# A change to a kernel

A Trainium2 kernel in Tile. Each change is traced through the code before it is run; then its result is given, and at the end why.

## The inputs

From the reference program:

~~~python
D_MODEL = 1024
BATCH = 1
SEQ = 512
DEPTH = 2
CTX_LEN = 256
GRID_W = 64
N_MIXERS = 3
N_MOD = 9
D_FF = 2816
NORM_EPS = 1e-6
S5_GROUP = 16
S5_GROUPS = D_MODEL // S5_GROUP
S5_STATE = 64
S5_BLOCK = 128
S5_DT_MIN = 1e-3
S5_DT_MAX = 1e-1
GLA_HEADS = 4
GLA_DK = D_MODEL // 2 // GLA_HEADS
GLA_DV = D_MODEL // GLA_HEADS
GLA_RANK = 16
GLA_TAU = 16.0
HGRN_DK = 128
HGRN_HEADS = D_MODEL // HGRN_DK
HGRN_DV = D_MODEL // HGRN_HEADS
LIN_CHUNK = 64
N_S5 = len(range(0, DEPTH, N_MIXERS))
N_GLA = len(range(1, DEPTH, N_MIXERS))
N_HGRN = len(range(2, DEPTH, N_MIXERS))
F32 = jnp.float32
kernel_name = 'hybrid_s5_gla_hgrn2_prefix_trunk'
~~~

The reference program's inputs, by name, type and shape:

~~~text
x: float32 [1, 512, 1024]
c: float32 [1, 1024]
ctx: float32 [1, 256, 1024]
c_ctx: float32 [1024]
ada_w: float32 [2, 1024, 9216]
ada_b: float32 [2, 9216]
norm_w: float32 [2, 3, 1024]
ffn_w_in: float32 [2, 2, 1024, 5632]
ffn_w_out: float32 [2, 2, 2816, 1024]
s5_a_re: float32 [1, 2, 64, 64]
s5_a_im: float32 [1, 2, 64, 64]
s5_log_step: float32 [1, 2, 64]
s5_b_re: float32 [1, 2, 64, 64, 16]
s5_b_im: float32 [1, 2, 64, 64, 16]
s5_c_re: float32 [1, 2, 64, 16, 64]
s5_c_im: float32 [1, 2, 64, 16, 64]
s5_d: float32 [1, 1024]
s5_w_glu: float32 [1, 1024, 2048]
s5_b_glu: float32 [1, 2048]
gla_w_in: float32 [1, 1024, 3104]
gla_w_gate: float32 [1, 2, 16, 512]
gla_b_gate: float32 [1, 2, 512]
gla_norm_w: float32 [1, 256]
gla_w_out: float32 [1, 1024, 1024]
hgrn_w_in: float32 [0, 1024, 5120]
hgrn_lb_logits: float32 [2, 2, 1024]
hgrn_norm_w: float32 [0, 128]
hgrn_w_out: float32 [0, 1024, 1024]
final_norm_w: float32 [1024]
~~~

## The kernel

This version passes the check below. Parts that the changes do not touch are left out, as marked.

~~~python
import math
from contextlib import ExitStack
import concourse.bass as bass
import concourse.tile as tile
from concourse import mybir
from concourse.masks import make_identity
F32 = mybir.dt.float32
F32R = mybir.dt.float32r
AF = mybir.ActivationFunctionType
ALU = mybir.AluOpType
PSUM = bass.MemoryType.PSUM
DRAM = bass.MemoryType.DRAM
P = 128
D = 1024
KT = D // P
SEQ = 512
CTX = 256
TOK = SEQ + CTX
# ... lines 19 to 27 left out
class Core:
    def __init__(self, tc, stack):
        self.tc = tc
        self.nc = tc.nc
        nc = self.nc
        self.const = stack.enter_context(tc.tile_pool(name="const", bufs=1))
        self.wp = stack.enter_context(tc.tile_pool(name="wp", bufs=1))
        self.ps = stack.enter_context(tc.tile_pool(name="ps", bufs=1, space=PSUM))
        self.tmp = stack.enter_context(tc.tile_pool(name="tmp", bufs=1))
        self.queue = []
        self.ones = self.const.tile([P, P], F32, name="ones")
        nc.vector.memset(self.ones, 1.0)
        self.eps = self.const.tile([P, 1], F32, name="eps")
        nc.vector.memset(self.eps, EPS)
        self.xT = self.const.tile([P, KT, TOK], F32, name="xT")
        self.hp = stack.enter_context(tc.tile_pool(name="hp", bufs=1))
        self.ident = self.const.tile([P, P], F32, name="ident")
        make_identity(nc, self.ident)
        self.nspare = 0
        self.nslot = [0, 0]
        self.more, self.nmore = None, 0
    def bank(self, name="bank"):
        return self.ps.tile([P, 512], F32, tag="bank", name=name, bufs=6)
    def aux(self, name="aux"):
        return self.ps.tile([P, 512], F32, tag="aux", name=name, bufs=2)
# ... lines 53 to 68 left out
    def slot(self, hi, dtype=F32R):
# ... lines 70 to 74 left out
        return self.wp.tile([P, UNIT], dtype, tag=t, name=t, bufs=5)
    def raw(self):
        return self.wp.tile([P, UNIT], F32, tag="wraw", name="wraw", bufs=4)
# ... lines 78 to 100 left out
    def squares(self, s, e):
        nc = self.nc
        n = e - s
        acc = self.tmp.tile([P, 384], F32, tag="ssq", name="ssq", bufs=2)[:, :n]
        nc.scalar.activation(acc, self.xT[:, 0, s:e], AF.Square)
        for k in range(1, KT):
            sq = self.tmp.tile([P, 384], F32, tag="nt", name="sq", bufs=2)[:, :n]
# ... lines 108 to 110 left out
    def rstd(self, parts, count=D, scale=1.0):
# ... lines 112 to 119 left out
        v, y, z = (self.tmp.tile([P, 4], F32, tag=f"rs{i}", name="rs", bufs=2)[:, :nt] for i in range(3))
# ... lines 121 to 137 left out
    def norm(self, s, e, sc, sh, put, steps=0, gap=3):
# ... lines 139 to 143 left out
        def rest(y):
            r = self.spread(y)
            for k in range(KT):
                t = self.tmp.tile([P, 384], F32, tag="nt", name="nt", bufs=2)
# ... lines 148 to 163 left out
    def ffn(self, tokens, first, parts, last, gate, w_in, w_out, mids_pool, fill=lambda: (), after=None, early=0):
# ... lines 165 to 183 left out
        def hidden(j, w, s, e, k_outer):
# ... lines 185 to 193 left out
            sg = self.tmp.tile([P, 512], F32, tag="sg", name="sg", bufs=2)[:, :e - s]
            mh, ml = mids[j]
            nc.scalar.activation(sg, banks[0][:, :e - s], AF.Silu)
            nc.vector.tensor_mul(sg, sg, banks[1][:, :e - s])
            nc.scalar.copy(out=mh[:, o], in_=sg)
            nc.vector.tensor_tensor(out=ml[:, o], in0=sg, in1=mh[:, o].bitcast(F32), op=ALU.subtract)
# ... lines 200 to 215 left out
        todo = list(fill())
# ... lines 217 to 248 left out
class Mods:
    def __init__(self, core, ins):
        self.c, self.ins = core, ins
        nc, const = core.nc, core.const
        names = [("c_ctx", 8), ("c", 8), ("norm_w", 48), ("final_norm_w", 8), ("s5_b_glu", 16),
                 ("gla_b_gate", 8), ("gla_norm_w", 2)]
        rows = sum(n for _, n in names)
        self.cols = const.tile([P, rows + 144], F32, name="cols")
        at, self.at = 0, {}
        raw = core.tmp.tile([P, P], F32, tag="sg", name="colraw", bufs=2)
        for name, n in names:
            ap = ins[name]
            flat = ap if len(ap.shape) == 1 else ap.rearrange(" ".join("abcd"[:len(ap.shape)]) + " -> (" + " ".join("abcd"[:len(ap.shape)]) + ")")
            core.dma(raw[at:at + n, :], flat.rearrange("(n p) -> n p", p=P))
            self.at[name] = at
            at += n
        b = core.aux()
        nc.tensor.transpose(b[:, :rows], raw[:rows, :], core.ident[:rows, :rows])
        nc.vector.tensor_copy(out=self.cols[:, :rows], in_=b[:, :rows])
        for l in range(2):
            raw = core.tmp.tile([P, P], F32, tag="sg", name="colraw", bufs=2)
            core.dma(raw[:72, :], ins["ada_b"][l].rearrange("(n p) -> n p", p=P))
            b = core.aux()
            nc.tensor.transpose(b[:, :72], raw[:72, :], core.ident[:72, :72])
            nc.vector.tensor_copy(out=self.cols[:, rows + 72 * l:rows + 72 * (l + 1)], in_=b[:, :72])
            self.at["ada_b", l] = rows + 72 * l
        self.cs = const.tile([P, 2, KT], F32, name="cs")
        nc.scalar.activation(self.cs.rearrange("p v k -> p (v k)"), self.cols[:, 0:16], AF.Silu)
        self.csr = const.tile([P, 4, KT], F32R, name="csr")
        nc.scalar.copy(out=self.csr[:, 0:2], in_=self.cs)
        nc.vector.tensor_tensor(out=self.csr[:, 2:4], in0=self.cs, in1=self.csr[:, 0:2].bitcast(F32), op=ALU.subtract)
        self.fold = const.tile([4, 2], F32, name="fold")
        nc.vector.tensor_tensor(out=self.fold, in0=core.ident[:4, 0:2], in1=core.ident[:4, 2:4], op=ALU.add)
        self.mod = [const.tile([P, 2, 9, KT], F32, name=f"mod{l}") for l in range(2)]
        self.sc = [[const.tile([P, 2, KT], F32, name=f"sc{l}{i}") for i in range(3)] for l in range(2)]
        self.hg = [[const.tile([P, 2, KT], F32, name=f"hg{l}{i}") for i in range(2)] for l in range(2)]
    def col(self, name, i=0, n=1):
        return self.cols[:, self.at[name] + i:self.at[name] + i + n]
    def load(self, l, m, q, place):
        src = self.ins["ada_w"][l].rearrange("(k p) e -> p k e", p=P)
        ws = []
        for part in range(4):
            w = place().rearrange("p (k e) -> p k e", k=2)
            self.c.dma(w, src[:, 2 * part:2 * part + 2, m * D + q * 512:m * D + (q + 1) * 512])
            ws.append(w)
        return ws
    def block(self, l, m, q, ws=None, split=True):
        c, nc = self.c, self.c.nc
        ws = ws or self.load(l, m, q, c.raw if split else c.spare)
        b = c.bank()
        rows = 4 if split else 2
        for part, w in enumerate(ws):
            ms = [t.rearrange("p (k e) -> p k e", k=2) for t in c.parts(w.rearrange("p k e -> p (k e)"))] if split else [w]
            for k in range(2):
                kt = 2 * part + k
                st = self.csr[:, :, kt] if split else self.cs[:, :, kt]
                for i, mv in enumerate(ms):
                    nc.tensor.matmul(b[:rows], st, mv[:, k], start=(kt == 0 and i == 0),
                                     stop=(kt == KT - 1 and i == len(ms) - 1))
        r = c.tmp.tile([4, 512], F32, tag="sg", name="adar", bufs=2)[:rows]
        nc.scalar.copy(out=r, in_=b[:rows])
        t = c.aux()
        for i in range(4):
            nc.tensor.matmul(t[:, 2 * i:2 * i + 2], r[:, i * P:(i + 1) * P], self.fold[:rows], start=True, stop=True)
        self.columns(l, m, q, t)
    def by_vector(self, l, m, q, pool):
        nc = self.c.nc
        acc = pool.tile([P, 2, 512], F32, tag="adaacc", name="adaacc", bufs=1)
        for part, w in enumerate(self.load(l, m, q, self.c.raw)):
            for v in range(2):
                for k in range(2):
                    col = self.cs[:, v, 2 * part + k:2 * part + k + 1]
                    if part == 0 and k == 0:
                        nc.vector.tensor_scalar(out=acc[:, v], in0=w[:, k], scalar1=col, scalar2=None, op0=ALU.mult)
                    else:
                        nc.vector.scalar_tensor_tensor(out=acc[:, v], in0=w[:, k], scalar=col, in1=acc[:, v],
                                                       op0=ALU.mult, op1=ALU.add)
        t = self.c.aux()
        for i in range(4):
            for v in range(2):
                nc.tensor.matmul(t[:, 2 * i + v:2 * i + v + 1], acc[:, v, i * P:(i + 1) * P], self.c.ones[:, 0:1],
                                 start=True, stop=True)
        self.columns(l, m, q, t)
    def columns(self, l, m, q, t):
        o = m * KT + q * 4
        bias = self.cols[:, self.at["ada_b", l] + o:self.at["ada_b", l] + o + 4]
        self.c.nc.vector.tensor_tensor(out=self.mod[l][:, :, m, q * 4:q * 4 + 4],
                                       in0=t[:, :8].rearrange("p (i v) -> p v i", v=2),
                                       in1=bias.unsqueeze(1).to_broadcast([P, 2, 4]), op=ALU.add)
    def scale(self, l, i, v0=0):
        w = self.col("norm_w", (l * 3 + i) * KT, KT)
        self.c.nc.vector.scalar_tensor_tensor(out=self.sc[l][i][:, v0:], in0=self.mod[l][:, v0:, 3 * i + 1, :],
                                              scalar=1.0, in1=w.unsqueeze(1).to_broadcast([P, 2 - v0, KT]),
                                              op0=ALU.add, op1=ALU.mult)
    def half_gate(self, l, i, v0=0):
        self.c.nc.vector.tensor_scalar(out=self.hg[l][i][:, v0:], in0=self.mod[l][:, v0:, 2 + 6 * i, :], scalar1=0.5,
                                       scalar2=None, op0=ALU.mult)
    def pair(self, t):
        return t[:, 0], t[:, 1]
    def shift(self, l, i):
        return self.mod[l][:, 0, 3 * i], self.mod[l][:, 1, 3 * i]
G5 = 64
C5 = 16
S5P = 64
L5 = 8
N5 = TOK // L5
# ... lines 355 to 362 stand in the diff
        self.T = dram.tile([P, L5, D], F32, name="s5T")
        self.U = dram.tile([KT, P, L5, N5], F32, name="s5U")
        self.Y = dram.tile([KT, P, L5, N5], F32, name="s5Y")
    def small(self, name):
        return self.pool.tile([P, 64], F32, tag="small", name=name, bufs=10)
    def ts(self, out, a, s1, s2, op0, op1=None):
        if op1 is None:
            self.c.nc.vector.tensor_scalar(out=out, in0=a, scalar1=s1, scalar2=None, op0=op0)
        else:
            self.c.nc.vector.tensor_scalar(out=out, in0=a, scalar1=s1, scalar2=s2, op0=op0, op1=op1)
        return out
    def tt(self, out, a, b, op):
        self.c.nc.vector.tensor_tensor(out=out, in0=a, in1=b, op=op)
        return out
    def stt(self, out, a, s, b, op0, op1):
        self.c.nc.vector.scalar_tensor_tensor(out=out, in0=a, scalar=s, in1=b, op0=op0, op1=op1)
        return out
    def round(self, out, a, scale, shift=0.0):
        self.ts(out, a, scale, shift, ALU.mult, ALU.add)
        self.ts(out, out, ROUND, None, ALU.add)
        self.ts(out, out, ROUND, None, ALU.subtract)
        return out
    def horner(self, out, x, coefs):
        self.ts(out, x, coefs[0], None, ALU.mult)
        for c in coefs[1:]:
            self.stt(out, out, c, x, ALU.add, ALU.mult)
        return out
    def exp(self, out, x):
        k, r = self.small("ek"), self.small("er")
        self.ts(r, x, -87.0, 88.0, ALU.max, ALU.min)
        self.round(k, r, 1.4426950408889634)
        self.stt(r, k, -0.693359375, r, ALU.mult, ALU.add)
        self.stt(r, k, 2.12194440e-4, r, ALU.mult, ALU.add)
        self.horner(out, r, [1 / 5040, 1 / 720, 1 / 120, 1 / 24, 1 / 6, 0.5, 1.0])
        self.ts(out, out, 1.0, None, ALU.add)
        self.ts(k, k, 127.0, 8388608.0, ALU.add, ALU.mult)
        ki = self.pool.tile([P, 64], mybir.dt.int32, tag="smalli", name="eki", bufs=1)
        self.c.nc.vector.tensor_copy(out=ki, in_=k)
        self.tt(out, out, ki.bitcast(F32), ALU.mult)
        return out
    def sincos(self, cos, sin, x):
        k, r, q, f = self.small("sk"), self.small("sr"), self.small("sq"), self.small("sf")
        self.round(k, x, 2.0 / math.pi)
        r = self.stt(r, k, -1.5703125, x, ALU.mult, ALU.add)
        for c in (-4.8351287841796875e-4, -3.13855707645416259765625e-7, -6.077100628276710e-11):
            self.stt(r, k, c, r, ALU.mult, ALU.add)
        self.round(f, k, 0.25, -0.375)
        self.stt(q, f, -4.0, k, ALU.mult, ALU.add)
        r2 = self.tt(self.small("sr2"), r, r, ALU.mult)
        sp = self.horner(self.small("ssp"), r2, [1 / 362880, -1 / 5040, 1 / 120, -1 / 6])
        self.stt(sp, sp, 1.0, r, ALU.add, ALU.mult)
        cp = self.horner(self.small("scp"), r2, [-1 / 3628800, 1 / 40320, -1 / 720, 1 / 24, -0.5])
        self.ts(cp, cp, 1.0, None, ALU.add)
        d = self.tt(r2, cp, sp, ALU.subtract)
        odd = self.ts(r, q, 1.0, None, ALU.is_equal)
        q3 = self.ts(f, q, 3.0, None, ALU.is_equal)
        neg = self.tt(k, odd, q3, ALU.add)
        self.tt(neg, neg, d, ALU.mult)
        self.tt(sin, sp, neg, ALU.add)
        self.tt(cos, cp, neg, ALU.subtract)
        two = self.ts(q, q, 2.0, None, ALU.is_equal)
        self.tt(f, f, two, ALU.add)
        self.tt(odd, odd, two, ALU.add)
        self.ts(f, f, -2.0, 1.0, ALU.mult, ALU.add)
        self.ts(odd, odd, -2.0, 1.0, ALU.mult, ALU.add)
        self.tt(sin, sin, f, ALU.mult)
        self.tt(cos, cos, odd, ALU.mult)
    def cmul(self, ore, oim, a, b, t1, t2):
        self.tt(t1, a[1], b[1], ALU.mult)
        self.tt(t2, a[1], b[0], ALU.mult)
        self.tt(ore, a[0], b[0], ALU.mult)
        self.tt(ore, ore, t1, ALU.subtract)
        self.tt(oim, a[0], b[1], ALU.mult)
        self.tt(oim, oim, t2, ALU.add)
    def discretize(self):
        c, nc, pool, ins = self.c, self.c.nc, self.pool, self.ins
        raw = pool.tile([64, 3, P], F32, tag="s5raw", name="s5raw", bufs=1)
        c.dma(raw[:, 0, :], dview(ins["s5_a_re"], 0, [(P, 64), (1, P)]))
        c.dma(raw[:, 1, :], dview(ins["s5_a_im"], 0, [(P, 64), (1, P)]))
        ls = pool.tile([64, 2], F32, tag="s5ls", name="s5ls", bufs=1)
        c.dma(ls, dview(ins["s5_log_step"], 0, [(2, 64), (1, 2)]))
# ... lines 444 to 450 left out
        are, aim, lst = par[:, 0], par[:, 1], par[:, 2]
# ... lines 452 to 481 left out
        self.sa = self.spar.tile([P, 2, 64], F32, tag="s5sa", name="s5sa", bufs=1)
        self.sb = self.spar.tile([P, 2, 64], F32, tag="s5sb", name="s5sb", bufs=1)
# ... lines 484 to 487 left out
    def bcmul(self, out, s0, step, z, kt, vec, conj=False):
        ore, oim = (out[:, part, z].rearrange("p q c s -> p s q c") for part in range(2))
        shape = [P, L5, 4, C5]
        pw = [fview(self.asc, part * 576 + s0 * 64 + z * 32 + 4 * kt, [(64 * step, L5), (1, 4), (0, C5)]) for part in range(2)]
# ... lines 492 to 501 left out
    def prepare(self, kt):
        c, nc, pool, ins = self.c, self.c.nc, self.pool, self.ins
        st = {}
        def load_c():
            cn = pool.tile([P, 2, 2, S5P], F32, tag="s5cn", name="s5cn", bufs=1)
            b0 = pool.tile([P, 2, 2, 4, C5], F32, tag="s5b0", name="s5b0", bufs=1)
            for part, nm in enumerate(("s5_c_re", "s5_c_im")):
                c.dma(cn[:, part], dview(ins[nm], kt * 8 * C5 * S5P, [(S5P, P), (G5 * C5 * S5P, 2), (1, S5P)]))
            for part, nm in enumerate(("s5_b_re", "s5_b_im")):
                for z in range(2):
                    c.dma(b0[:, part, z], dview(ins[nm], (z * G5 + kt * 8) * S5P * C5,
# ... lines 513 to 530 left out
            for z in range(2):
# ... lines 532 to 534 left out
                co = [fview(self.coef, part * 64 + z * 32 + 4 * kt, [(1, 4), (0, C5)]) for part in range(2)]
                self.cmul(bb[:, 0, z], bb[:, 1, z], co, (b0[:, 0, z], b0[:, 1, z]), t1, t2)
            st.update(ct=ct, cb=cb, bb=bb)
        def make_e():
            e = pool.tile([P, 2, 2, 4, C5, L5], F32, tag="s5e", name="s5e", bufs=1)
            self.bcmul(e, 7, -1, 0, kt, st["bb"])
            self.bcmul(e, 0, 1, 1, kt, st["bb"])
            st["e"] = e
        def make_r(part):
# ... lines 544 to 550 left out
            c.store(self.R[kt][part], r.rearrange("p z x -> p (z x)"))
        def make_k():
# ... lines 553 to 562 left out
            for z in range(2):
                c.store(self.K[z, :, kt * P:(kt + 1) * P], k[:, z * P:(z + 1) * P])
        def make_g():
            g = pool.tile([P, 2, 2, 4, C5, L5], F32, tag="s5e", name="s5g", bufs=1)
            self.bcmul(g, 1, 1, 0, kt, st["ct"], conj=True)
            self.bcmul(g, 8, -1, 1, kt, st["ct"], conj=True)
            for part in range(2):
                for h in range(2):
                    for z in range(2):
                        dst = dview(self.O[kt], (z * P + part * 64) * UNIT + h * P, [(UNIT, 64), (2 * P, 4), (1, P)])
                        c.dma(dst, g[64 * h:64 * h + 64, part, z].rearrange("p q c s -> p q (c s)"))
        return [load_c, make_e, lambda: make_r(0), lambda: make_r(1), make_k, make_g]
    def lags(self):
# ... lines 576 to 579 left out
        c.dma(dr, dview(self.ins["s5_d"], 0, [(C5, G5), (1, C5)]))
# ... lines 581 to 601 left out
    def load_u(self, pool, kt, name, bufs=2):
        u = pool.tile([P, 8, N5], F32, tag="u", name=name, bufs=bufs)
        self.c.dma(u, dview(self.U, kt * P * TOK, [(N5, P), (C5 * TOK, 8), (1, N5)]))
# ... lines 605 to 620 left out
    def states(self, tp):
        c, nc = self.c, self.c.nc
        r = c.scratch()
        for kt in range(KT):
            rv = []
            for a in range(2):
                rm = tp.tile([P, UNIT], F32, tag="rm", name="rm", bufs=8)
                c.dma(rm, self.R[kt][a])
                rv.append(rm.rearrange("p (z q x) -> p z q x", z=2, q=4))
            u = self.load_u(tp, kt, "u1")
            for q in range(4):
                b = c.bank()
                for a in range(2):
                    for z in range(2):
                        for g in range(2):
                            nc.tensor.matmul(b[64 * g:64 * g + 64, (a * 2 + z) * N5:(a * 2 + z + 1) * N5],
                                             rv[a][:, z, q, 64 * g:64 * g + 64], u[:, 2 * q + g], start=True, stop=True)
                dst = fview(r, 4 * kt + q, [(32, 4), (128, N5)])
                src = b[:, :4 * N5].rearrange("p (x n) -> p x n", x=4)
                (nc.scalar.copy if q % 2 else nc.vector.tensor_copy)(out=dst, in_=src)
        self.r = r
# ... lines 642 to 658 left out
    def outputs(self, pool):
# ... lines 660 to 663 left out
        for kt in range(KT):
            x = xs[kt % 2]
            u = self.load_u(pool, kt, "u2", 3)
            om = [pool.tile([P, UNIT], F32, tag="om", name="om", bufs=4) for _ in range(2)]
            for z in range(2):
                c.dma(om[z], self.O[kt][z])
            tm = pool.tile([P, L5, P], F32, tag="tm", name="tm", bufs=2)
            c.dma(tm, self.T[:, :, kt * P:(kt + 1) * P])
            tg = pool.tile([P, P, L5], F32, tag="tg", name="tg", bufs=2)
            nc.scalar.copy(out=tg.rearrange("p x i -> p i x"), in_=tm)
            for g in range(2):
                for a in range(2):
                    def move(copy, z, to, at, cnt):
                        src = fview(r, at * 128 + a * 64 + z * 32 + 4 * kt, [(1, 4), (128, cnt)], 64 * g, 64)
# ... lines 678 to 695 left out
            c.store(dview(self.Y, kt * P * TOK, [(N5, P), (C5 * TOK, 8), (1, N5)]), y)
    def glu(self, pool, parts, last, after):
        c, nc, m = self.c, self.c.nc, self.m
        wg = self.ins["s5_w_glu"][0].rearrange("(k p) e -> p k e", p=P)
# ... lines 700 to 710 left out
        def step(j, w, s, e):
# ... lines 712 to 720 left out
            sg = c.tmp.tile([P, 512], F32, tag="sg", name="sg", bufs=2)[:, :n]
            nc.scalar.activation(sg, banks[1][:, :n], AF.Sigmoid, bias=m.col("s5_b_glu", KT + j))
            nc.vector.scalar_tensor_tensor(out=sg, in0=banks[0][:, :n], scalar=m.col("s5_b_glu", j), in1=sg,
                                           op0=ALU.add, op1=ALU.mult)
            for i, a, z in kinds(s, e):
                nc.vector.scalar_tensor_tensor(out=c.xT[:, j, a:z], in0=sg[:, a - s:z - s],
# ... lines 727 to 740 left out
DV = 256
RANK = 16
CH = 128
NCH = SEQ // CH
class GLA:
    def __init__(self, core, mods, ins, keep):
        self.c, self.m, self.ins, self.keep = core, mods, ins, keep
        with core.tc.tile_pool(name="gset", bufs=1) as tp:
            self.constants(core, keep, tp)
    def constants(self, core, keep, tp):
# ... lines 751 to 761 left out
        for k in range(7):
            m = keep.tile([P, P], U8, name=f"gm{k}")
# ... lines 764 to 766 left out
        self.zero = keep.tile([P, 1], F32, name="gz")
        nc.vector.memset(self.zero, 0.0)
    def run(self, pool, pieces, after):
        c, nc, m, ins = self.c, self.c.nc, self.m, self.ins
        win = ins["gla_w_in"][0].rearrange("(k p) e -> p k e", p=P)
        wout = ins["gla_w_out"][0].rearrange("(k p) e -> p k e", p=P)
# ... lines 773 to 775 left out
        H = [dict() for _ in range(HEADS)]
# ... lines 777 to 779 left out
        def fill(n):
            for _ in range(min(n, len(queue))):
                while loaded[0] < min(3, len(queue)):
                    if queue[loaded[0]][0]:
                        queue[loaded[0]][0]()
                    loaded[0] += 1
                queue.pop(0)[1]()
                loaded[0] -= 1
# ... lines 788 to 798 left out
        def weights_q(h):
            H[h]["wq"] = c.weight(win[:, :, h * DK:(h + 1) * DK])
            H[h]["q"] = pool.tile([P, SEQ], F32, tag="gq", name="gq", bufs=2)
# ... lines 802 to 804 left out
        def weights_r(h, t):
            H[h]["wr", t] = c.weight(win[:, :, RO + h * DV + t * P:RO + h * DV + (t + 1) * P])
            if t == 0:
                H[h]["r"] = pool.tile([P, 2, SEQ], F32, tag="gr", name="gr", bufs=2)
# ... lines 809 to 820 left out
        def proj_v(h, t):
            b = c.bank()
            ts = slice(t * P, (t + 1) * P)
            for k in range(KT):
                w, wc = H[h]["wv"][k // 4], slice(k % 4 * DV, (k % 4 + 1) * DV)
                o, st, sp = b[:, :DV], k == 0, k == KT - 1
                nc.tensor.matmul(o, hh[:, k, ts], w[0][:, wc], start=st, stop=False)
                nc.tensor.matmul(o, hh[:, k, ts], w[1][:, wc], start=False, stop=False)
                nc.tensor.matmul(o, hl[:, k, ts], w[0][:, wc], start=False, stop=sp)
# ... lines 830 to 854 left out
        def add_r(h):
            for t in range(2):
                add(lambda t=t: weights_r(h, t), lambda t=t: proj_r(h, t))
        def add_out(h):
            for d in range(KT):
                add((lambda d=d: weights_out(h, d // 4)) if d % 4 == 0 else None, lambda d=d: project_out(h, d))
        def gates(h):
            cf = pool.tile([P, NCH, CH], F32, tag="gcf", name="gcf", bufs=1)
            cb = pool.tile([P, NCH, CH + 1], F32, tag="gcb", name="gcb", bufs=1)
            xc = pool.tile([P, 2, CTX + 1], F32, tag="gxc", name="gxc", bufs=1)
            wg = pool.tile([32, 2, DK], F32, tag="gwg", name="gwg", bufs=1)
            nc.gpsimd.memset(wg, 0.0)
            for z in range(2):
                c.dma(wg[16 * z:16 * z + 16, z], ins["gla_w_gate"][0, z, :, h * DK:(h + 1) * DK])
            lg, ab = [], []
            for z in range(2):
                lz = pool.tile([P, TOK], F32, tag="glg", name="glg", bufs=2)
                bias = m.col("gla_b_gate", 4 * z + h)
                for s in (0, 384):
                    b = c.bank()
                    a = c.tmp.tile([P, 384], F32, tag=("ssq", "nt")[z], name="gab", bufs=2)
# ... lines 876 to 896 left out
            scan(xc[:, 0, :CTX], lg[0][:, :CTX])
            scan(xc[:, 1, 1:], lg[1][:, :CTX])
            H[h].update(cf=cf, cb=cb, xc=xc)
        def level(h, e, s):
            cf, cb, q, k = H[h]["cf"], H[h]["cb"], H[h]["q"], H[h]["k"]
            n, nb = 2 ** e, SEQ // 2 ** (e + 1)
            nbc = CH // (2 * n)
            b = c.aux()
            if e < 0:
                for i in range(NCH):
                    nc.tensor.matmul(b[:, i * CH:(i + 1) * CH], k[:, CTX + i * CH:CTX + (i + 1) * CH],
                                     q[:, i * CH:(i + 1) * CH], start=True, stop=True)
                nc.vector.scalar_tensor_tensor(out=s, in0=b.rearrange("p (a i) -> p a i", a=NCH), scalar=2.0,
                                               in1=c.ident.unsqueeze(1).to_broadcast([P, NCH, CH]),
                                               op0=ALU.mult, op1=ALU.mult)
                return
            ef = c.tmp.tile([P, SEQ], F32, tag="sg", name="gef", bufs=2)
            eb = pool.tile([P, SEQ], F32, tag="geb", name="geb", bufs=2)
            def half(t, side):
                return fview(t, side * n, [(2 * n, nb), (1, n)])
            def args(t, width, side):
                return fview(t, side * n, [(width, NCH), (2 * n, nbc), (1, n)])
            def mid(t, width, at):
                return fview(t, at, [(width, NCH), (2 * n, nbc), (0, n)])
            def out4(t, side):
                return fview(t, side * n, [(CH, NCH), (2 * n, nbc), (1, n)])
            for t, o, wd, at, flip in ((cf, ef, CH, n - 1, 0), (cb, eb, CH + 1, n, 0)):
                nc.vector.tensor_tensor(out=out4(o, 0), in0=mid(t, wd, at), in1=args(t, wd, 0), op=ALU.subtract)
                nc.vector.tensor_tensor(out=out4(o, 1), in0=args(t, wd, 1), in1=mid(t, wd, at), op=ALU.subtract)
                nc.scalar.activation(o, o, AF.Exp, scale=1.0 / 16.0)
            kc = pool.tile([P, SEQ], F32, tag="gkc", name="gkc", bufs=2)
            qc = pool.tile([P, SEQ], F32, tag="gqc", name="gqc", bufs=2)
            kx = k[:, CTX:]
            nc.vector.tensor_tensor(out=half(kc, 0), in0=fview(k, CTX, [(2 * n, nb), (1, n)]), in1=half(ef, 0), op=ALU.mult)
            nc.vector.tensor_tensor(out=half(kc, 1), in0=fview(k, CTX + n, [(2 * n, nb), (1, n)]), in1=half(eb, 1), op=ALU.mult)
            nc.vector.tensor_tensor(out=half(qc, 0), in0=half(q, 0), in1=half(eb, 0), op=ALU.mult)
            nc.vector.tensor_tensor(out=half(qc, 1), in0=half(q, 1), in1=half(ef, 1), op=ALU.mult)
            for i in range(NCH):
                nc.tensor.matmul(b[:, i * CH:(i + 1) * CH], kc[:, i * CH:(i + 1) * CH], qc[:, i * CH:(i + 1) * CH],
                                 start=True, stop=True)
            nc.vector.copy_predicated(s, self.masks[e].unsqueeze(1).to_broadcast([P, NCH, CH]),
                                      b.rearrange("p (a i) -> p a i", a=NCH))
        def decays(h):
            cf, cb, xc, q, k = (H[h][n] for n in ("cf", "cb", "xc", "q", "k"))
            ef = c.tmp.tile([P, SEQ], F32, tag="sg", name="gef", bufs=2)
            eb = pool.tile([P, SEQ], F32, tag="geb", name="geb", bufs=2)
            qf = pool.tile([P, SEQ], F32, tag="gkc", name="gqf", bufs=2)
            qb = pool.tile([P, SEQ], F32, tag="gqc", name="gqb", bufs=2)
            tot = pool.tile([P, 2, NCH], F32, tag="gtot", name="gtot", bufs=2)
            i16 = 1.0 / 16.0
            kf = pool.tile([P, CTX + 3 * CH], F32, tag="glg", name="gkf", bufs=2)
            kb = pool.tile([P, CTX + 3 * CH], F32, tag="glg", name="gkb", bufs=2)
            nc.vector.tensor_scalar(out=kf[:, :CTX], in0=xc[:, 0, :CTX], scalar1=-1.0,
                                    scalar2=xc[:, 0, CTX - 1:CTX], op0=ALU.mult, op1=ALU.add)
            nc.vector.tensor_tensor(out=kf[:, CTX:].rearrange("p (a i) -> p a i", a=3),
                                    in0=cf[:, 0:3, CH - 1:CH].to_broadcast([P, 3, CH]), in1=cf[:, 0:3, :],
                                    op=ALU.subtract)
            nc.scalar.activation(kf, kf, AF.Exp, scale=i16)
            nc.scalar.activation(kb[:, :CTX], xc[:, 1, :CTX], AF.Exp, scale=i16)
            nc.scalar.activation(kb[:, CTX:].rearrange("p (a i) -> p a i", a=3), cb[:, 1:4, :CH], AF.Exp, scale=i16)
            nc.scalar.activation(tot[:, 0], cf[:, :, CH - 1], AF.Exp, scale=i16)
            nc.scalar.activation(tot[:, 1], cb[:, :, CH], AF.Exp, scale=i16)
            nc.vector.tensor_mul(kf, k[:, :CTX + 3 * CH], kf)
            nc.vector.tensor_mul(kb[:, :CTX], k[:, :CTX], kb[:, :CTX])
            nc.vector.tensor_mul(kb[:, CTX:], k[:, CTX + CH:], kb[:, CTX:])
            nc.scalar.activation(ef.rearrange("p (a i) -> p a i", a=NCH), cf, AF.Exp, scale=i16)
            nc.vector.tensor_mul(qf, q, ef)
            nc.vector.tensor_tensor(out=eb.rearrange("p (a i) -> p a i", a=NCH),
                                    in0=cb[:, :, CH:CH + 1].to_broadcast([P, NCH, CH]), in1=cb[:, :, :CH],
                                    op=ALU.subtract)
            nc.scalar.activation(eb, eb, AF.Exp, scale=i16)
            nc.vector.tensor_mul(qb, q, eb)
# ... lines 969 to 975 stand in the diff
                    nc.tensor.transpose(b[:, (i - i0) * P:(i - i0 + 1) * P], kk[:, i * P:(i + 1) * P], c.ident)
                nc.scalar.copy(out=kt[:, i0:i1].rearrange("p a i -> p (a i)"), in_=b[:, :(i1 - i0) * P])
            H[h]["kt", z] = kt
        def states(h, z):
            kt, v, tot = H[h]["kt", z], H[h]["v"], H[h]["tot"]
            b = c.aux()
            for i in range(2):
                nc.tensor.matmul(b[:, :DV], kt[:, i], v[:, i], start=(i == 0), stop=(i == 1))
            st = c.xT[:, 4 * z, :CTX]
            nc.scalar.copy(out=st, in_=b[:, :DV])
            sts = [st]
            for n, i in enumerate((2, 1, 0) if z else (0, 1, 2)):
                b = c.aux()
                nc.tensor.matmul(b[:, :DV], kt[:, 2 + i], v[:, 2 + i + z], start=True, stop=True)
                nx = c.xT[:, 4 * z + n + 1, :CTX]
                nc.vector.scalar_tensor_tensor(out=nx, in0=sts[-1], scalar=tot[:, z, i + z:i + z + 1],
                                               in1=b[:, :DV], op0=ALU.mult, op1=ALU.add)
                sts.append(nx)
            H[h]["st", z] = sts[::-1] if z else sts
        def outputs(h):
            v, s, (qf, qb) = H[h]["v"], H[h]["s"], H[h]["qd"]
            st = [H[h]["st", z] for z in range(2)]
            sqs, gs = [], []
            for t in range(2):
                ob = c.bank()
                dv = slice(t * P, (t + 1) * P)
                for i in range(NCH):
                    o = ob[:, i * CH:(i + 1) * CH]
                    cs = slice(i * CH, (i + 1) * CH)
                    nc.tensor.matmul(o, v[:, 2 + i, dv], s[:, i], start=True, stop=False)
                    nc.tensor.matmul(o, st[0][i][:, dv], qf[:, cs], start=False, stop=False)
# ... lines 1007 to 1013 stand in the diff
                gs.append(g)
            H[h].update(sqs=sqs, gs=gs)
        def normed(h, y):
            r = c.spread(y)
            oh = pool.tile([P, 2, SEQ], F32R, tag="gr", name="goh", bufs=2)
            ol = pool.tile([P, 2, SEQ], F32R, tag="gol", name="gol", bufs=1)
            for t, g in enumerate(H[h]["gs"]):
                nc.vector.tensor_mul(g, g, r)
                nc.scalar.copy(out=oh[:, t], in_=g)
                nc.vector.tensor_tensor(out=ol[:, t], in0=g, in1=oh[:, t].bitcast(F32), op=ALU.subtract)
            H[h]["o"] = oh, ol
        wl = c.weight(win[:, :, LO:LO + 32])
        weights_k(0)
        weights_q(0)
        weights_v(0)
        for s, e in pieces:
            c.ensure(e)
            proj_low(wl, s, e)
            proj_k(0, s, e)
            if s >= CTX:
                proj_q(0, s, e)
            if e < TOK:
                for t in range(s // P, e // P):
                    proj_v(0, t)
        add_v(0, 4)
        add_r(0)
        add_k(1)
# ... lines 1041 to 1052 stand in the diff
            fill(n - 5)
            transposes(h, 0)
            fill(min(n, 1))
            transposes(h, 1)
            fill(min(n, 2))
            states(h, 0)
            fill(min(n, 1))
            states(h, 1)
            fill(min(n, 1))
            outputs(h)
            if not last:
                gates(h + 1)
            y = c.rstd(H[h]["sqs"], DV, 0.5)
# ... lines 1066 to 1082 stand in the diff
        for i in range(2):
            weights_out(HEADS - 1, i)
        for s, e in pieces[1:]:
            for d in range(KT):
                project_out(HEADS - 1, d, s, e)
            after(s, e)
def hybrid_trunk(tc, ins, out):
    nc = tc.nc
    with ExitStack() as stack:
        core = Core(tc, stack)
        dram = stack.enter_context(tc.tile_pool(name="dram", bufs=1, space=DRAM))
        mods = Mods(core, ins)
        keep = stack.enter_context(tc.tile_pool(name="keep", bufs=1))
        gla = GLA(core, mods, ins, keep)
        def pool(name):
            return tc.tile_pool(name=name, bufs=1, reuse_waits="tile")
        both, halves = (0, TOK), [(0, 384), (384, 768)]
        thirds = [(0, 256), (256, 512), (512, 768)]
        lat = thirds[1:]
        with pool("load") as lp:
            xin = [lp.tile([P, D], F32, tag="xin", name="xin", bufs=6) for _ in range(TOK // P)]
            units = core.scratch()
            units = [units[:, i * UNIT:(i + 1) * UNIT] for i in range(12)] + \
                    [lp.tile([P, UNIT], F32, tag="adaw", name="adaw", bufs=4) for _ in range(4)]
            ada = {}
            def load(m, q):
                ada[m, q] = mods.load(0, m, q, lambda: units.pop(0))
            for t in range(TOK // P):
                core.dma(xin[t], ins["ctx"][0, t * P:(t + 1) * P] if t < 2 else ins["x"][0, (t - 2) * P:(t - 1) * P])
                if t == 2:
                    load(1, 0)
            for m, q in ((1, 1), (0, 0), (0, 1)):
                load(m, q)
            for t in range(TOK // P):
                for h in range(2):
                    b = core.bank()
                    for k in range(4):
                        nc.tensor.transpose(b[:, k * P:(k + 1) * P], xin[t][:, (4 * h + k) * P:(4 * h + k + 1) * P],
                                            core.ident)
                    ks = slice(4 * h, 4 * h + 4)
                    if t < 2:
                        dst, src = core.xT[:, ks, t * P:(t + 1) * P], b.rearrange("p (k t) -> p k t", k=4)
                    else:
                        dst = core.xT[:, ks, CTX:].rearrange("p k (w r) -> p k r w", r=8)[:, :, 2 * t - 4:2 * t - 2]
                        src = b.rearrange("p (k r w) -> p k r w", k=4, r=2)
                    (nc.scalar.copy if h else nc.vector.tensor_copy)(out=dst, in_=src)
            core.operand()
            for s, e in halves:
                core.norm_split(s, e, mods.pair(mods.sc[0][0]), mods.shift(0, 0), 1)
            for m, q in ((1, 0), (1, 1), (0, 0), (0, 1)):
                mods.block(0, m, q, ada[m, q])
            mods.scale(0, 0)
            core.ensure()
        def blk(m, q):
            return lambda: mods.block(0, m, q)
        def vec(l, m, q, pool):
            return lambda: mods.by_vector(l, m, q, pool)
        def ffn(l, i, tokens, first, parts, last, mp, fill=lambda: (), after=None, early=0):
            core.ffn(tokens, first, parts, last, mods.pair(mods.hg[l][i]), ins["ffn_w_in"][l, i],
                     ins["ffn_w_out"][l, i], mp, fill, after, early)
        def norm(l, i):
            return lambda s, e: core.norm_split(s, e, mods.pair(mods.sc[l][i]), mods.shift(l, i), 9)
# ... lines 1145 to 1151 stand in the diff
            prep = [f for kt in range(KT) for f in s5.prepare(kt)] + [s5.lags]
            for i, f in enumerate(prep):
                work.append(f)
# ... lines 1155 to 1160 stand in the diff
                def after(s, e):
                    if not box:
                        inner.close()
                        box.append(s5.inputs(norms.enter_context(pool("s5n"))))
                    box[0](s, e, 2 if e < TOK else 0)
                ffn(0, 0, both, halves, halves, thirds, mp, lambda: fill00(inner.enter_context(pool("s5p"))), after, 3)
        blocks = [(0, m, q) for m in (5, 7, 6, 8) for q in range(2)] + \
                 [(1, m, q) for m in (1, 0, 2, 4, 3, 5, 7, 6, 8) for q in range(2)]
        def ten(n):
            for _ in range(n):
                mods.block(*blocks.pop(0), split=False)
        def rest(n, pool):
            return [vec(*blocks.pop(0), pool) for _ in range(n)]
        ten(5)
        with pool("s5r") as sp:
            s5.states(sp)
        with pool("s5s") as sp:
# ... lines 1178 to 1183 stand in the diff
        with pool("more") as more:
            core.more, core.nmore = more, 3
            with pool("s5g") as sp:
                s5.glu(sp, halves, thirds, norm(0, 2))
            with pool("mid") as mp:
                ffn(0, 1, both, thirds, halves, thirds, mp,
                    lambda: rest(4, mp) + [lambda: (mods.scale(1, 0), mods.half_gate(1, 0))], norm(1, 0))
                ffn(1, 0, both, thirds, halves, thirds, mp,
                    lambda: rest(len(blocks), mp) + [lambda: ([mods.scale(1, i, i // 2) for i in (1, 2)],
                                                              mods.half_gate(1, 1, 1))], norm(1, 1))
            core.more = None
        with pool("gla") as gp:
            gla.run(gp, thirds, norm(1, 2))
        with pool("mid") as mp, pool("more") as core.more:
            ffn(1, 1, (CTX, TOK), lat, [(CTX, TOK)], lat, mp)
        with pool("fin") as fp:
            ys = [fp.tile([P, SEQ], F32, tag="fy", name="fy", bufs=KT) for _ in range(KT)]
            for s, e in thirds[1:]:
                r = core.spread(core.rstd([core.squares(s, e)]))
                w0, w1 = (s - CTX) // 8, (e - CTX) // 8
                for k in range(KT):
                    nc.vector.scalar_tensor_tensor(out=ys[k].rearrange("p (r w) -> p r w", r=8)[:, :, w0:w1],
                                                   in0=grid(core.xT[:, k, s:e]), scalar=mods.col("final_norm_w", k),
                                                   in1=grid(r), op0=ALU.mult, op1=ALU.mult)
            for t in range(SEQ // P):
                o = fp.tile([P, D], F32, tag="fo", name="fo", bufs=2)
                for h in range(2):
                    b = core.bank()
                    for k in range(4):
                        nc.tensor.transpose(b[:, k * P:(k + 1) * P], ys[4 * h + k][:, t * P:(t + 1) * P], core.ident)
                    (nc.scalar.copy if h else nc.vector.tensor_copy)(out=o[:, h * 512:(h + 1) * 512], in_=b)
                core.dma(out[0, t * P:(t + 1) * P], o)
_INS = ['x', 'c', 'ctx', 'c_ctx', 'ada_w', 'ada_b', 'norm_w', 'ffn_w_in', 'ffn_w_out',
        's5_a_re', 's5_a_im', 's5_log_step', 's5_b_re', 's5_b_im', 's5_c_re', 's5_c_im', 's5_d',
        's5_w_glu', 's5_b_glu', 'gla_w_in', 'gla_w_gate', 'gla_b_gate', 'gla_norm_w', 'gla_w_out',
        'final_norm_w']
def kernel(**inputs):
    import numpy as _np
    import concourse.bacc as _bacc
    from concourse.bass_utils import run_bass_kernel_spmd as _run
    nc = _bacc.Bacc("TRN2", target_bir_lowering=False, num_devices=1)
    arrays, ins = {}, {}
    for name in _INS:
        a = _np.ascontiguousarray(inputs[name])
        arrays[f"in_{name}_dram"] = a
        ins[name] = nc.dram_tensor(f"in_{name}_dram", a.shape, mybir.dt.from_np(a.dtype), kind="ExternalInput").ap()
    out = nc.dram_tensor("out_0_dram", (1, SEQ, D), F32, kind="ExternalOutput").ap()
    with tile.TileContext(nc, schedule_with_timeline_sim=True) as tc:
        hybrid_trunk(tc, ins, out)
    r = _run(nc, [arrays], core_ids=[0])
    return r.results[0]["out_0_dram"]
~~~

## The check

Each version is built for the chip and then run in the instruction-level simulator with its race detector on. The run must end, and the outputs must be finite and agree with the reference within bounds. A version can fail by a data race, a semaphore race, a deadlock, NaN or inf, wrong values, a read of memory that it has not written, or a refusal by the build. The simulator fills memory that was never written with NaN and refuses most reads of bytes that still belong to an earlier tile. Tile gives a tile its slot at its first write; tiles of one tag take their slots in the order in which the code first writes them, while other ready work may be reordered; a deadlock over slots is found when the kernel is built. The race detector takes semaphore waits and drains, with what follows from them, as order. Queue order serves between TensorE's matmuls and transposes, except in the row-tile case below; on another engine it does not order a compute instruction's write after an earlier compute instruction's read, whatever the distance. It also counts as data races, when nothing orders them, two engines on one PSUM bank and 32-partition quadrant, reads included; two matmuls from different row tiles of one tiling mode into one bank and quadrant; and two Pool instructions in which different Q7 cores both read or both write the same 16 partitions, the cores being counted from each operand's start partition. A wait on an engine's compute instruction covers its earlier compute instructions. Most reads of SBUF or PSUM bytes last written under another tensor's name are refused, padding included.

## Change 1, to the kernel above

~~~diff
--- before.py
+++ after.py
@@ -355,8 +355,8 @@
 NX5 = CTX // L5
 ROUND = 12582912.0
 class S5:
-    def __init__(self, core, mods, ins, dram, keep, pool):
-        self.c, self.m, self.ins, self.spar, self.pool = core, mods, ins, keep, pool
+    def __init__(self, core, mods, ins, dram, factors, pool):
+        self.c, self.m, self.ins, self.spar, self.pool = core, mods, ins, factors, pool
         self.R = [dram.tile([2, P, UNIT], F32, name=f"s5R{k}") for k in range(KT)]
         self.O = [dram.tile([2, P, UNIT], F32, name=f"s5O{k}") for k in range(KT)]
         self.K = dram.tile([2, P, D], F32, name="s5K")
@@ -969,7 +969,7 @@
             H[h].update(kd=(kf, kb), qd=(qf, qb), tot=tot)
         def transposes(h, z):
             kk = H[h]["kd"][z]
-            kt = pool.tile([P, 5, P], F32, tag="gkt", name="gkt", bufs=2)
+            kt = pool.tile([P, 5, P], F32, tag="gkt", name="gkt", bufs=1)
             for i0, i1 in ((0, 4), (4, 5)):
                 b = c.aux()
                 for i in range(i0, i1):
@@ -1007,7 +1007,7 @@
                     nc.tensor.matmul(o, st[1][i][:, dv], qb[:, cs], start=False, stop=True)
                 sq = pool.tile([P, SEQ], F32, tag="geb", name="gsq", bufs=2)
                 nc.scalar.activation(sq, ob, AF.Square)
-                g = c.tmp.tile([P, SEQ], F32, tag="sg", name="gg", bufs=2)
+                g = pool.tile([P, SEQ], F32, tag="gg", name="gg", bufs=2)
                 nc.vector.scalar_tensor_tensor(out=g, in0=ob, scalar=m.col("gla_norm_w", t), in1=H[h]["r"][:, t],
                                                op0=ALU.mult, op1=ALU.mult)
                 sqs.append(sq)
@@ -1041,12 +1041,17 @@
         add_q(1)
         gates(0)
         fill(2)
+        y = None
         for h in range(HEADS):
             s = H[h]["s"] = pool.tile([P, NCH, CH], F32, tag="gs", name="gs", bufs=1)
             for e in range(-1, 7):
                 level(h, e, s)
                 if h or e < 4:
                     fill(1)
+                if h and e == 1:
+                    normed(h - 1, y)
+                    add_r(h)
+                    add_out(h - 1)
             decays(h)
             last = h == HEADS - 1
             n = 0 if last or not queue else 8
@@ -1066,17 +1071,11 @@
             if h == 0:
                 add_v(1)
                 fill(2)
-                normed(h, y)
-                add_r(1)
-                add_out(0)
             elif not last:
                 add_k(h + 1)
                 add_q(h + 1)
                 fill(3)
-                normed(h, y)
                 add_v(h + 1)
-                add_r(h + 1)
-                add_out(h)
             else:
                 fill(len(queue))
                 normed(h, y)
@@ -1145,7 +1144,7 @@
         s5 = None
         def fill00(sp):
             nonlocal s5
-            s5 = S5(core, mods, ins, dram, keep, sp)
+            s5 = S5(core, mods, ins, dram, factors, sp)
             mods.pool = sp
             work = [blk(2, 0), blk(2, 1), lambda: mods.half_gate(0, 0), s5.discretize]
             ada = [blk(m, q) for m in (4, 3) for q in range(2)]
@@ -1155,6 +1154,8 @@
                 if i % 12 == 11 and ada:
                     work.append(ada.pop(0))
             return work + ada + [lambda: mods.scale(0, 1)]
+        held = stack.enter_context(ExitStack())
+        factors = held.enter_context(pool("s5c"))
         with pool("mid") as mp, ExitStack() as norms:
             with ExitStack() as inner:
                 box = []
@@ -1178,6 +1179,7 @@
             s5.scan(sp)
             ten(13)
             s5.outputs(sp)
+        held.close()
         mods.scale(0, 2)
         mods.half_gate(0, 1)
         core.operand()
~~~

### Trace

1. The hunks, in order.
- S5.__init__: `keep` becomes `factors`. `self.spar` now names another pool (tiles s5sa, s5sb).
- transposes: tag "gkt", [P, 5, P] fp32, 2560 B a slot, goes from two slots to one.
- outputs: `g` moves from c.tmp tag "sg" (2 slots) to pool tag "gg" (2 slots of 2048 B).
- GLA head loop: `y = None` is added. At e == 1 with h > 0 come normed(h-1, y), add_r(h) and add_out(h-1).
- Tail of the loop: the immediate normed/add_r/add_out are removed for h = 0..2. The last head keeps its immediate normed.
- fill00: passes `factors`.
- hybrid_trunk: opens pool "s5c" through the ExitStack `held`.
- After the s5s pool: `held.close()`.

2. Does `factors` exist before it is read? fill00 names it as a closure. The assignment `factors = held.enter_context(pool("s5c"))` runs before the ffn call that invokes fill00. `pool` is defined earlier in hybrid_trunk. The name is bound.

3. Pool nesting: after s5c is opened come mid, norms, inner, s5p and s5n, then s5r and s5s. All are inside `with` blocks that end before `held.close()`. The close is last in, first out. Are s5 factors read after it? The only S5 method called later is glu. Its printed lines read m.col, w_glu and core tiles. Lines 700 to 710 are left out. `self.asc`, `self.coef`, sa and sb belong to bcmul, prepare and, by their names, the scan, all before the close. No printed line reads them later.

4. Space in the GLA phase: gg adds 4096 B, gkt gives back 2560 B, so the net is +1536 B. The two printed s5 tiles alone, 512 B each, leave `keep` for this phase. Growth is at most 512 B against the previous version, and the total cannot be formed from the printed lines.

5. The held `y`. At h = 0, `y = c.rstd(H[h]["sqs"], DV, 0.5)` runs. At h = 1, e = -1, 0, 1 run, then normed(0, y). At h = 2 it is normed(1, y), with y from h = 1. At h = 3 it is normed(2, y), and the tail then does normed(3) with its own y. The printed rs tags are used only by rstd with two buffers, and there is no rstd between a y and its normed. `y = None` is never read, because the guard needs h nonzero.

6. Do the gs tiles survive three levels? In "sg", `gef` of levels 0 and 1 would have wanted both slots while g(0), g(1) waited for normed. In "gg" only outputs writes. gg(h) t = 0, 1 fill both slots. normed(h) reads and rewrites them during head h+1, and outputs(h+1) comes later in the code. This move lets the `gef` tiles of those levels go ahead while g waits for normed.

7. The "gr" order. It was r(0), oh(0), r(1), oh(1). Now normed(0) still precedes add_r(1), so the order is the same. r(h-1) has its last reader in outputs(h-1). Two slots hold oh(h-1) and r(h). The last readers of oh(h-1) are the project_out items, queued right after add_r(h) and drained before normed(h). "gol" has one slot under the same sequence. Nothing new blocks here.

8. The fill counts. Up to e = 1 of a head with h > 0, three fills run without r and out in the queue. They take the v items added before, and the body of add_v is left out. The FIFO order v, r, out is unchanged. At h = 3, `n` is 0, so the eight level fills must deliver v(3) and r(3). That rests on the same unseen count.

9. The gkt slot, one buffer. The printed order for every head is:
`transposes(h, 0)`, `transposes(h, 1)`, `states(h, 0)`, `states(h, 1)`.
kt(h,0) is written by `nc.scalar.copy(out=kt[:, i0:i1]...)` and stored in H[h]["kt", 0]. Its readers are the five matmuls of states(h, 0): `kt[:, i]` for i = 0, 1 and `kt[:, 2 + i]` for i = 0, 1, 2. kt(h,1) is first written by the copy in transposes(h, 1). With one slot that copy must wait until states(h, 0) has finished with kt(h,0). Question: can the scheduler pull states(h, 0) ahead of the copy?

10. That depends on what the matmuls of states(h, 0) need: kt(h,0), v, and `b = c.aux()`. `aux` has `bufs=2`. For h = 0, the aux tiles around this point in writing order are:
- A: transposes(0, 1), i0 = 0, four transposes.
- B: transposes(0, 1), i0 = 4, one transpose.
- C: states(0, 0), first pair of matmuls.
Any aux tile that the left-out fill items might add between B and C only lengthens the list. Tiles of one tag get their slots in this order. A and B are written by PE transposes that read kf/kb and ident, which are ready, so A and B occupy both aux slots. C can start only once A or B is released.

11. What releases A: its only reader is the scalar copy into kt(0,1), columns 0 to 3. What releases B: the copy into kt(0,1), column 4. Both write kt(0,1), which has no slot until kt(0,0) is released. kt(0,0) is released after states(0, 0), whose first matmul writes C. C waits for A or B. The cycle is closed: copy into kt(0,1) → release of kt(0,0) → matmul into C → release of A or B → copy into kt(0,1).

12. Does an alternative schedule escape? C before A or B is barred by the tag order. The copy of B before A's does not help, since either copy is the first write of the same kt tile. Fills use other work and cannot free an aux slot held by A or B. The two-slot version broke the cycle because kt(h,1) had its own slot. It occurs at h = 0 already, independent of timing.

13. Could it appear as a stale or overwritten read instead? A tile's release depends on all its accessors, so the slot is not handed over early. The outcome is a wait that never ends, not corrupted data.

14. Weighing. The pool move, gg, the held y and the gr order show no printed fault. The single gkt slot, with both transposes before the first states and only two aux banks, forms a certain cycle on every schedule. It should be found as a slot deadlock while the kernel is built. The unseen space total is a remote alternative. The forecast is a deadlock.

Verdict before the run: it deadlocks (chance of passing: 3 in 100).

### Result

The version deadlocked.

~~~text
DeadlockException: Deadlock detected!
Tile gcb_21205 (needed by I-21245, InstMemset from kernel.py::889) is waiting for a slot of tag 'gcb' (without tag= or offset=, a tile's tag is its name) of pool 'gla' (bufs=1); all of that tag's slots are held by gcb_20554.
Tile aux_20493 (needed by I-20494, InstMatmult from kernel.py::983) is waiting for a slot of tag 'aux' (without tag= or offset=, a tile's tag is its name) of pool 'ps' (bufs=2); all of that tag's slots are held by aux_20484, aux_20490.
Tile gkt_20483 (needed by I-20489, InstTensorCopy from kernel.py::977) is waiting for a slot of tag 'gkt' (without tag= or offset=, a tile's tag is its name) of pool 'gla' (bufs=1); all of that tag's slots are held by gkt_20473.
Tile whi_21072 (needed by I-21074, InstTensorCopy from kernel.py::66) is waiting for a slot of tag 'whi' (without tag= or offset=, a tile's tag is its name) of pool 'wp' (bufs=5); all of that tag's slots are held by whi_20632, whi_20638, whi_20855, whi_20862, whi_20914.
Tile wraw_21386 (needed by I-21387, InstDMACopy from kernel.py::54) is waiting for a slot of tag 'wraw' (without tag= or offset=, a tile's tag is its name) of pool 'wp' (bufs=4); all of that tag's slots are held by wraw_21070, wraw_21281, wraw_21288, wraw_21380.
Tile gwg_21950 (needed by I-21951, InstMemset from kernel.py::866) is waiting for a slot of tag 'gwg' (without tag= or offset=, a tile's tag is its name) of pool 'gla' (bufs=1); all of that tag's slots are held by gwg_21207.
Tile gv_20642 (needed by I-20668, InstTensorCopy from kernel.py::830) is waiting for a slot of tag 'gv' (without tag= or offset=, a tile's tag is its name) of pool 'gla' (bufs=1); all of that tag's slots are held by gv_19586.
Tile gxc_21949 (needed by I-21989, InstMemset from kernel.py::890) is waiting for a slot of tag 'gxc' (without tag= or offset=, a tile's tag is its name) of pool 'gla' (bufs=1); all of that tag's slots are held by gxc_21206.
[cut]
~~~

## Trying a fix

Steps 9 to 11 found this fault. In the message, gkt_20483 is kt(0,1), held off by gkt_20473, kt(0,0). aux_20493 is the first bank of states(0, 0), held off by aux_20484 and aux_20490, which await the copy at line 977. states(h, 0) must therefore precede transposes(h, 1).

~~~diff
--- before.py
+++ after.py
@@ -1059,7 +1059,7 @@
             transposes(h, 0)
             fill(min(n, 1))
+            states(h, 0)
+            fill(min(n, 2))
             transposes(h, 1)
-            fill(min(n, 2))
-            states(h, 0)
             fill(min(n, 1))
             states(h, 1)
~~~

All readers of kt(h,0), and the aux banks that they write, now precede transposes(h, 1) in tag order, so no reader of kt(h,0) waits for a bank that a transpose of kt(h,1) holds, and the single gkt slot can free. The saved slot and the deferred normed stay. The fills keep their number; v(h) must be complete two fills earlier, which the level fills likely ensure. A net 1536 B in the GLA phase and a hidden second slot cycle remain the risks. Chance of passing: 77 in 100.

The patched version passed the check.

The pass confirms the cycle is gone; the patched version was not run on a chip. The patch cures the fault and keeps the single "gkt" slot.

One phrase is too strong. "must therefore precede": with `bufs=2` in the starting kernel the other order passed. "A net 1536 B in the GLA phase" is wrong: that is the growth from "gg" and "gkt", and `s5sa` and `s5sb`, 1024 B together, leave `keep` for that phase, so it grows by at most 512 B. The `v(h)` count guessed at left-out lines.

## Why change 1 failed

The deciding rule, stated by the check's description, is that a tile gets its slot at its first write, and tiles of one tag are first written in written order. The scheduler therefore cannot move a blocked tag's later tile ahead of the tiles that hold its slots. In the starting kernel "gkt" had `bufs=2`, so z = 1 had its own slot and its copies freed both aux banks.

On a chip. The build stops while the instructions are being ordered, so no program exists and nothing reaches a chip.

The trace in hindsight. The forecast was right, with the true cause. Steps 9 to 11 decided it, with step 10 counting the two aux slots. Step 6 says "In "gg" only outputs writes", which is false: `nc.vector.tensor_mul(g, g, r)` in `normed` writes them too, though `outputs` alone allocates them.

Step 10 left open whether fill items come between B and C. The message's numbers leave room there for one transpose and one copy, so none did.

Steps 7 and 8 rest on queue counts from left-out lines, and steps 3 and 4 on left-out tiles. The patched version, which keeps the `factors` pool, "gg" and the deferred `normed`, settles those for the check.

To carry over. When a tag drops to one slot, list in written order the second tile's first write and the first tile's last reader. Then check whether that reader needs a slot of another tag, here a two-slot PSUM tag, that only the blocked write would free.
